# A change to a kernel

A Trainium2 kernel in Tile. Each change is traced through the code before it is run; then its result is given, and at the end why.

## The inputs

From the reference program:

~~~python
D_MODEL = 1024
BATCH = 1
SEQ = 512
DEPTH = 2
GRID_W = 64
CTX_LEN = 256
N_MIXERS = 2
N_MOD = 9
D_FF = 2816
GMLP_D_FF = 6 * D_MODEL
GMLP_HALF = GMLP_D_FF // 2
CHUNK = 128
GMLP_GROUPS = 8
HEAD_DIM = 128
N_HEADS = D_MODEL // HEAD_DIM
N_KV_HEADS = 2
Q_DIM = N_HEADS * HEAD_DIM
KV_DIM = N_KV_HEADS * HEAD_DIM
ROPE_THETA = 10000.0
Q_BLOCK = 128
LN_EPS = 1e-5
RMS_EPS = 1e-6
ALPHA = (2.0 * DEPTH) ** 0.25
BETA = (8.0 * DEPTH) ** -0.25
N_A = (DEPTH + 1) // 2
N_B = DEPTH // 2
kernel_name = "hybrid_gmlp_gqa_macaron_deepnorm_dit"
_drawn_inputs = setup_inputs
def setup_inputs(seed: int = 0) -> dict:
    key = jax.random.key(seed)
    ks = jax.random.split(key, 20)
    f32 = jnp.float32
    nrm = lambda k, shape, s: jax.random.normal(k, shape, f32) * s
    return {
        "x": nrm(ks[0], (BATCH, SEQ, D_MODEL), 1.0),
        "c": nrm(ks[1], (BATCH, D_MODEL), 1.0),
        "ctx": nrm(ks[2], (BATCH, CTX_LEN, D_MODEL), 1.0),
        "c_ctx": nrm(ks[3], (D_MODEL,), 1.0),
        "w_mod": nrm(ks[4], (DEPTH, D_MODEL, N_MOD * D_MODEL), D_MODEL ** -0.5),
        "b_mod": nrm(ks[5], (DEPTH, N_MOD * D_MODEL), 0.02),
        "ln_g": 1.0 + nrm(ks[6], (DEPTH, 3, D_MODEL), 0.02),
        "ln_b": nrm(ks[7], (DEPTH, 3, D_MODEL), 0.02),
        "ffn_w_in": nrm(ks[8], (DEPTH, 2, D_MODEL, 2 * D_FF), D_MODEL ** -0.5),
        "ffn_w_out": nrm(ks[9], (DEPTH, 2, D_FF, D_MODEL), BETA * D_FF ** -0.5),
        "gmlp_w_in": nrm(ks[10], (N_A, D_MODEL, GMLP_D_FF), D_MODEL ** -0.5),
        "gmlp_ln_g": 1.0 + nrm(ks[11], (N_A, GMLP_HALF), 0.02),
        "gmlp_ln_b": nrm(ks[12], (N_A, GMLP_HALF), 0.02),
        "gmlp_w_s": nrm(ks[13], (N_A, GMLP_GROUPS, CHUNK, CHUNK), CHUNK ** -0.5),
        "gmlp_b_s": 1.0 + nrm(ks[14], (N_A, GMLP_GROUPS, CHUNK), 0.02),
        "gmlp_w_out": nrm(ks[15], (N_A, GMLP_HALF, D_MODEL), BETA * GMLP_HALF ** -0.5),
        "attn_w_qkv": nrm(ks[16], (N_B, D_MODEL, Q_DIM + 2 * KV_DIM), D_MODEL ** -0.5),
        "attn_q_norm": 1.0 + nrm(ks[17], (N_B, HEAD_DIM), 0.02),
        "attn_k_norm": 1.0 + nrm(ks[18], (N_B, HEAD_DIM), 0.02),
        "attn_w_o": nrm(ks[19], (N_B, Q_DIM, D_MODEL), BETA * Q_DIM ** -0.5),
    }
def setup_inputs(seed=0):
    import zlib
    import numpy as np
    out = dict(_drawn_inputs(seed))
    spreads = {}
    factors = {'ctx': 6.167,
     'b_mod': 3.42,
     'gmlp_ln_g': 8.0,
     'gmlp_ln_b': 8.0,
     'gmlp_b_s': 8.0,
     'attn_q_norm': 8.0,
     'attn_k_norm': 8.0}
    for name, (base, spread) in spreads.items():
        noise = np.random.default_rng([zlib.crc32(name.encode()), seed]).standard_normal(out[name].shape)
        drawn = base * np.exp(spread * noise) if base else spread * noise
        out[name] = __import__('jax').numpy.asarray(drawn.astype(out[name].dtype))
    for name, factor in factors.items():
        out[name] = (out[name] * factor).astype(out[name].dtype)
    return out
~~~

## The kernel

This version passes the check below. Parts that the changes do not touch are left out, as marked.

~~~python
from contextlib import ExitStack, contextmanager, nullcontext
import concourse.bass as bass
import concourse.tile as tile
from concourse import bass_isa, mybir
from concourse.masks import make_identity
F32 = mybir.dt.float32
F32R = mybir.dt.float32r
AF = mybir.ActivationFunctionType
ALU = mybir.AluOpType
AX = mybir.AxisListType
P = 128
D = 1024
KD = D // P
LAT = 512
CTX = 256
NB_LAT = LAT // P
NB_CTX = CTX // P
NB = NB_LAT + NB_CTX
TOK = LAT + CTX
DEPTH = 2
N_MOD = 9
D_FF = 2816
GMLP_HALF = 3072
GMLP_CH = GMLP_HALF // P
GMLP_GROUPS = 8
HEAD_DIM = 128
N_HEADS = 8
N_KV = 2
GRID_W = 64
ALPHA = (2.0 * DEPTH) ** 0.25
LN_EPS = 1e-5
RMS_EPS = 1e-6
FFN_CHUNKS = [4, 4, 2, 4, 4, 4]
GMLP_CHUNKS = [4, 4, 4, 4, 4, 4]
W_BUFS = 10
RAW_BUFS = 6
MRAW_BUFS = 2
LATER = 2
OPEN = 4
HALF = 3
HT = HALF * P
MOD_PLAN = [
# ... lines 43 to 50 left out
    def __init__(self, tc, engine):
        self.tc, self.engine = tc, engine
    def __getattr__(self, name):
        f = getattr(self.engine, name)
        def call(*args, **kwargs):
            return self.tc.keep_in_program_order(f(*args, **kwargs))
        return call
class Backbone:
    def __init__(self, tc, io):
        self.tc, self.nc, self.io = tc, tc.nc, io
        nc = tc.nc
        self.pe, self.dve, self.act = Pinned(tc, nc.tensor), nc.vector, nc.scalar
        self.sp = Pinned(tc, nc.sync)
    def run(self):
        tc = self.tc
        with (
            tc.tile_pool(name="const", bufs=1) as self.const,
            tc.tile_pool(name="main", bufs=1) as self.main,
            tc.tile_pool(name="small", bufs=2) as self.small,
            tc.tile_pool(name="dram", bufs=1, space=bass.MemoryType.DRAM) as self.dram,
        ):
            with ExitStack() as self.psum_stack:
                self.psum_layout(0)
                self.body()
    def psum_layout(self, pairs):
        self.psum_stack.close()
        pool = self.tc.tile_pool(name=f"psum{pairs}", bufs=8 - 2 * pairs, space=bass.MemoryType.PSUM)
        self.psum, self.pairs = self.psum_stack.enter_context(pool), pairs
    def bank(self):
        return self.psum.tile([P, 512], F32, tag="ps", name="ps")
    def pair(self):
        return self.psum.tile([P, 1024], F32, tag="pp", bufs=self.pairs, name="pp")
    def box(self, name, dt=F32R):
        return self.main.tile([P, 3072], dt, tag="box", bufs=9, name=name)
    def q(self, *shape):
        return self.main.tile([P, *shape], F32, tag="q", bufs=6, name="q")
    def sm(self, shape, name, bufs=4, dt=F32):
        if shape == [P]:
            name, bufs = "s512", 3
        return self.small.tile([P, *shape], dt, tag=name, name=name, bufs=bufs)
    def mm(self, out, lhsT, rhs, start, stop, **kw):
        self.pe.matmul(out, lhsT, rhs, start=start, stop=stop, **kw)
    def tp(self, out, in_):
        n = in_.shape[0]
        self.pe.transpose(out, in_, self.ident[0:n, 0:n])
    def split(self, hi, lo, src):
        i = self.act.copy(hi, src)
        self.dve.tensor_tensor(lo, src, hi.bitcast(F32), ALU.subtract)
        return i.ins
    def rstd(self, var, n, mul=None, eps=LN_EPS):
        ve = self.sm([n], f"ve{n}")
        rs = self.sm([n], f"rs{n}")
        if mul is None:
            self.dve.tensor_scalar(ve, var, eps, None, ALU.add)
        else:
            self.dve.tensor_scalar(ve, var, mul, eps, ALU.mult, ALU.add)
        self.last_rstd = self.nc.gpsimd.tensor_tensor(rs, ve, self.mhalf[:, 0:1].to_broadcast([P, n]), ALU.pow).ins
        return rs
    def weight_order(self):
        io = self.io
        jobs = []
        def ffn(l, s, strassen=True, kernel_start=False):
            wi = io["ffn_w_in"][l, s].rearrange("(k p) f -> p k f", p=P)
            wo = io["ffn_w_out"][l, s]
            def cut(o, f, half):
                return wi[:, 4 * half : 4 * half + 4, o + f * P : o + f * P + P]
            if strassen:
                order = [(x, half) for x in range(OPEN) for half in range(2)]
                if kernel_start:
                    order.sort(key=lambda x: x[1])
                jobs.append(("u", [cut(0, f, half) for f, half in order]))
            f0 = 0
            for n in FFN_CHUNKS:
                for f in range(f0, f0 + n):
                    if strassen:
                        srcs = [cut(0, f, 0), cut(D_FF, f, 0), cut(D_FF, f, 1), cut(0, f, 1)]
                        jobs.append(("r" if f < OPEN else "s", srcs))
                    else:
                        jobs.append(("u", [cut(o, f, half) for o in (0, D_FF) for half in range(2)]))
                out(wo, f0, n)
                f0 += n
        def out(wo, f0, n):
            for half in range(2):
                s = slice(half * 512, half * 512 + 512)
                jobs.append(("u", [wo[f * P : f * P + P, s] for f in range(f0, f0 + n)]))
# ... lines 136 to 140 left out
        first = jobs.pop(0)[1]
# ... lines 142 to 167 left out
    def load_raw(self):
        while self.raw_live < RAW_BUFS and self.wsrc:
            src = self.wsrc.pop(0)
            raw = self.main.tile([P, 512], F32, tag="raw", bufs=RAW_BUFS, name="raw")
            dst = raw if len(src.shape) == 2 else raw[:, :].rearrange("p (a b) -> p a b", b=src.shape[2])
            self.sp.dma_start(dst, src)
            self.wraw.append(raw)
            self.raw_live += 1
    def take(self):
        self.load_raw()
        return self.wraw.pop(0)
    def drop(self, n):
        self.raw_live -= n
        self.load_raw()
    def sums(self):
        return self.main.tile([P, 512], F32, tag="sums", bufs=3, name="sums")
    def unit_of(self, src):
        w = self.main.tile([P, 2, 512], F32R, tag="w", bufs=W_BUFS, name="w")
        self.split(w[:, 0], w[:, 1], src)
        return w
    def units(self, jobs):
        dve = self.dve
        for kind, srcs in jobs:
            if kind == "u":
                for _ in srcs:
                    w = self.unit_of(self.take())
                    self.drop(1)
                    yield w
                continue
            g1 = self.take()
            if kind == "s":
                yield self.unit_of(g1)
            u1, u2 = self.take(), self.take()
            s1, s2 = self.sums(), self.sums()
            dve.tensor_tensor(s1, u1, u2, ALU.add)
            dve.tensor_tensor(s2, s1, g1, ALU.subtract)
            yield self.unit_of(s2)
            s3 = self.sums()
            dve.tensor_tensor(s3, g1, u1, ALU.subtract)
            w = self.unit_of(s3)
            self.drop(2)
            yield w
            yield self.unit_of(s1)
            g2 = self.take()
            if kind == "s":
                yield self.unit_of(g2)
            w = self.unit_of(u2)
            self.drop(1)
            yield w
            dve.tensor_tensor(s2, g2, s2, ALU.subtract)
            w = self.unit_of(s2)
            self.drop(1)
            yield w
    def pump(self, most=9):
        while self.wlive + self.reserve < W_BUFS and most:
            w = next(self.unit, None)
            if w is None:
                return
            self.wready.append(w)
            self.wlive += 1
            most -= 1
    def weights(self, n):
        while len(self.wready) < n:
            assert self.wlive + self.reserve < W_BUFS
            self.pump(1)
        out, self.wready = self.wready[:n], self.wready[n:]
        return out
    def release(self, n):
        self.wlive -= n
    def filler_raw(self):
        while len(self.mraw) < MRAW_BUFS and self.mseq:
            raw = self.main.tile([P, 512], F32, tag="mraw", bufs=MRAW_BUFS, name="mraw")
            self.sp.dma_start(raw, self.mseq.pop(0))
            self.mraw.append(raw)
    def next_raw(self):
        self.filler_raw()
        return self.mraw.pop(0)
    def spare(self):
        return self.main.tile([P, 512], F32, tag="mraw", bufs=MRAW_BUFS, name="spare")
    def acc(self):
        return self.main.tile([P, 512], F32, tag="acc", bufs=2, name="acc")
    def mod_unit(self, l, i):
# ... lines 250 to 252 left out
        if gate:
            self.gates[l, i] = self.dram.tile([2, D], F32, name=f"gate{l}{i}")
            for c in range(nconds):
                nc.gpsimd.dma_start(self.gates[l, i][c : c + 1, :], io["b_mod"][l, i * D : i * D + D].unsqueeze(0))
        for half in range(2):
            accs = [self.acc() for _ in range(nconds)]
            for k in range(KD):
                raw = self.next_raw()
                for c in range(nconds):
                    cs = self.cs[:, c * KD + k : c * KD + k + 1]
                    if k:
                        dve.scalar_tensor_tensor(accs[c], raw, cs, accs[c], ALU.mult, ALU.add)
                    else:
                        dve.tensor_scalar(accs[c], raw, cs, None, ALU.mult)
                self.filler_raw()
                if k % 2:
                    yield
            for c in range(nconds):
                out = self.main.tile([P, 512], F32, tag="row", bufs=2, name="row")
                nc.gpsimd.partition_all_reduce(out, accs[c], P, bass_isa.ReduceOp.add)
                if gate:
                    nc.gpsimd.dma_start(
                        self.gates[l, i][c : c + 1, half * 512 : half * 512 + 512], out[0:1, :], accum_op=ALU.add
                    )
                else:
                    self.later(lambda c=c, half=half, out=out: self.mod_column(l, c, i * KD + half * 4, out))
        self.later(lambda: self.mod_done.add((l, i)))
    def later(self, f):
        self.pending.append([LATER, f])
    def mod_column(self, l, c, j, row):
        for kk in range(4):
            junk = self.sm([P], "junk", 2)
            self.dve.scalar_tensor_tensor(
                junk, row[:, kk * P : kk * P + P], 1.0, self.ident, ALU.mult, ALU.mult,
                accum_out=self.modT[l][:, c, j + kk : j + kk + 1],
            )
        m = self.modT[l][:, c, j : j + 4]
        self.dve.tensor_tensor(m, m, self.bT[:, l, j : j + 4], ALU.add)
    def residual_srcs(self, nblocks):
        for half in range(2):
            s = slice(half * 512, half * 512 + 512)
            for b in range(nblocks):
                if self.zhat is not None:
                    yield self.zhat[b][:, s]
                elif b < NB_LAT:
                    yield self.io["x"][0, b * P : b * P + P, s]
                else:
                    yield self.io["ctx"][0, (b - NB_LAT) * P : (b - NB_LAT) * P + P, s]
    def residual_unit(self, prev, nblocks):
        rows = None
        for half in range(2):
# ... lines 304 to 310 left out
            for b in range(nblocks):
# ... lines 312 to 319 left out
                yield
    def add_to_z(self, b, half, src):
        s = slice(half * 512, half * 512 + 512)
        op = ALU.add if (b, half) in self.z_begun else ALU.bypass
        self.z_begun.add((b, half))
        self.nc.gpsimd.dma_start(self.zsum[b][:, s], src, accum_op=op)
    def begin_sublayer(self, n, l, i, nblocks, prev):
        self.z_begun = set()
        self.zsum = [self.dram.tile([P, D], F32, name=f"zsum{n}_{b}") for b in range(nblocks)]
# ... lines 329 to 334 left out
        first = 1 if (l, i + 2) in MOD_PLAN[n] else 0
# ... lines 336 to 340 left out
        self.filler = (s for u in units for s in u)
    def fill(self, n=1):
        for _ in range(n):
            with self.behind():
                for x in self.pending:
                    x[0] -= 1
                while self.pending and self.pending[0][0] < 0:
                    self.pending.pop(0)[1]()
                next(self.filler, None)
    @contextmanager
    def behind(self):
        with ExitStack() as stack:
            for i in (self.last_rstd, self.last_low):
                if i is not None:
                    stack.enter_context(self.tc.issue_after(i))
            yield
    def need(self, *units):
        for u in units:
            while u not in self.mod_done:
                self.fill()
    def load_gate(self, l, i, nblocks):
        self.need((l, i))
        gate = self.main.tile([P, 2, D], F32, tag="gate", bufs=1, name="gate")
        for c in range(2 if nblocks > NB_LAT else 1):
            self.sp.dma_start(gate[:, c], self.gates[l, i][c : c + 1, :].to_broadcast([P, D]))
        self.gate = gate
    def mod_vectors(self, l, i, nconds, prev):
        dve = self.dve
        A = self.sm([2, KD], "modA", 2)
        B = self.sm([2, KD], "modB", 2)
# ... lines 371 to 381 left out
    def new_h(self, kind, ntok=TOK):
        self.kind = kind
        if kind == "s":
            self.comb = {}
            for name in ("B11", "B21"):
                self.new_comb(name)
        else:
            self.h = [
                [self.box("h")[:, 0 : 4 * ntok].rearrange("p (k t) -> p k t", k=4) for _ in range(2)]
                for _ in range(2)
            ]
    def new_comb(self, name):
        self.comb[name] = self.box("comb")[:, :].rearrange("p (x k t) -> p x k t", x=2, k=4)
    def h_part(self, b, half):
        s = slice(b * P, b * P + P)
        if self.kind == "s":
            c = self.comb["B21" if half else "B11"]
            return c[:, 0, :, s], c[:, 1, :, s]
        return self.h[0][half][:, :, s], self.h[1][half][:, :, s]
    def hk(self, x, k):
        return self.h[x][k // 4][:, k % 4]
    def h_transposes(self, b, half):
        ps = self.bank()
        for kk in range(4):
            k = half * 4 + kk
            self.tp(ps[:, kk * P : kk * P + P], self.z[b][:, k * P : k * P + P])
        return ps
    def h_affine(self, b, half, ps, on_dve, h32):
        c = 0 if b < NB_LAT else 1
        for kk in range(4):
            k = half * 4 + kk
            s = slice(kk * P, kk * P + P)
            sc, bi = self.A[:, c, k : k + 1], self.B[:, c, k : k + 1]
            if on_dve:
                self.dve.tensor_scalar(h32[:, s], ps[:, s], sc, bi, ALU.mult, ALU.add)
            else:
                self.act.activation(h32[:, s], ps[:, s], AF.Identity, bias=bi, scale=sc)
    def h_modulate(self, *parts):
        out = []
        for b, half, ps, on_dve in parts:
# ... lines 422 to 424 left out
        lows = []
        for hi, lo, src in out:
# ... lines 427 to 431 left out
    def make_h(self, b):
        banks = [self.h_transposes(b, half) for half in range(2)]
        if self.kind == "s":
            self.combine(b, banks)
            return
        for low in self.h_modulate((b, 0, banks[0], False), (b, 1, banks[1], True)):
            self.last_low = low().ins
    def combine(self, b, banks):
        dve = self.dve
        if "T1" not in self.comb:
            for name in ("T2", "T3", "T1", "T4", "B22"):
                self.new_comb(name)
        s = slice((b - HALF) * P, (b - HALF) * P + P)
        part = lambda name, x: self.comb[name][:, x, :, s]
        cut = lambda t: t[:, :].rearrange("p (k t) -> p k t", t=P)
        h1, h2 = self.q(512), self.q(512)
        self.h_affine(b, 0, banks[0], False, h1)
        self.h_affine(b, 1, banks[1], True, h2)
        h1, h2 = cut(h1), cut(h2)
        def put(name, src):
            hi, lo = part(name, 0), part(name, 1)
            self.act.copy(hi, src)
            self.last_low = dve.tensor_tensor(lo, src, hi.bitcast(F32), ALU.subtract).ins
        t1, t2, t4 = cut(self.spare()), cut(self.spare()), cut(self.q(512))
        f32 = lambda name, x: part(name, x).bitcast(F32)
        dve.tensor_tensor(t1, h1, f32("B11", 0), ALU.subtract)
        dve.tensor_tensor(t1, t1, f32("B11", 1), ALU.subtract)
        dve.tensor_tensor(t2, h2, t1, ALU.subtract)
        put("T2", t2)
        dve.tensor_tensor(h1, h2, h1, ALU.subtract)
        put("T3", h1)
        put("T1", t1)
        dve.tensor_tensor(t4, f32("B21", 0), t2, ALU.subtract)
        dve.tensor_tensor(t4, t4, f32("B21", 1), ALU.add)
        put("T4", t4)
        put("B22", h2)
    def norm_stats(self, st):
        mv = self.sm([2], "mv")
        self.dve.bn_aggr(mv, st)
        return mv, self.rstd(mv[:, 1:2], 1)
    def norm_bias(self, mv, rs):
        nb = self.sm([1], "nb")
        self.dve.scalar_tensor_tensor(nb, mv[:, 0:1], -1.0, rs, ALU.mult, ALU.mult)
        return nb
    def products(self, ps, b, acts, ws, order=None):
        n = len(acts)
        for f in range(n):
            ahi, alo = acts[f](b)
            w = ws[f]
            self.mm(ps, ahi, w[:, 0], f == 0, False)
            self.mm(ps, ahi, w[:, 1], False, False)
            self.mm(ps, alo, w[:, 0], False, f == n - 1)
    def gated(self, b, half, ps, factor):
        s = slice(half * 512, half * 512 + 512)
        tmp = self.q(512)
        c = 0 if b < NB_LAT else 1
        self.dve.scalar_tensor_tensor(tmp, ps, factor, self.gate[:, c, s], ALU.mult, ALU.mult)
        return tmp
    def accumulate(self, b, half, acts, ws, factor):
        ps = self.bank()
        self.products(ps, b, acts, ws)
        self.add_to_z(b, half, self.gated(b, half, ps, factor))
    def close(self, b, acts, ws, factor, st):
        n = len(acts)
        banks = [self.bank(), self.bank()]
        for half in range(2):
            self.products(banks[half], b, acts, ws[half * n : half * n + n])
        def add(half):
            z = self.z[b][:, half * 512 : half * 512 + 512]
            self.dve.tensor_tensor(z, z, self.gated(b, half, banks[half], factor), ALU.add)
            self.dve.bn_stats(st[:, half], z)
        return add
    def out_proj(self, acts, factor, nblocks, end=None):
        n = len(acts)
        if end is None:
            for half in range(2):
                ws = self.weights(n)
                for b in range(nblocks):
                    self.accumulate(b, half, acts, ws, factor)
                    self.pump(1)
                    if b % 3 == 1:
                        self.fill()
                self.release(n)
                self.pump()
        else:
            ws = self.weights(2 * n)
            self.pump()
            end.run(nblocks, lambda b, st: self.close(b, acts, ws, factor, st))
            self.release(2 * n)
    def hook(self):
        if self.hooks:
            self.hooks.pop(0)()
    def product(self, ps, name, go_on=False):
        (w,) = self.weights(1)
        c = self.comb[name]
        for k in range(4):
            s = slice(k * P, k * P + P)
            first, last = not go_on and k == 0, k == 3
            kw = dict(skip_group_check=True) if go_on else {}
            self.mm(ps, w[:, 0, s], c[:, 0, k], first, False, **kw)
            self.mm(ps, w[:, 0, s], c[:, 1, k], False, False, **kw)
            self.mm(ps, w[:, 1, s], c[:, 0, k], False, last, **kw)
        self.release(1)
        self.pump(2)
    def part_bank(self):
        return self.bank()[:, 0:HT]
    def open_first(self):
        v, g = self.pieces.pop(0), self.pieces.pop(0)
        b1 = self.part_bank()
        self.product(b1, "B11")
        self.act.copy(v, b1)
        return v, g, b1
    def open_second(self, v, g, b1):
        self.product(b1, "B21", True)
        self.act.activation(g, b1, AF.Silu)
        return v, g
    def new_pieces(self):
        t = self.main.tile([P, 5, HT], F32, tag="gate", bufs=1, name="pieces")
        self.pieces = [self.acc()[:, 0:HT] for _ in range(2)] + [t[:, x] for x in range(5)] + [self.q(512)[:, 0:HT]]
    def opening(self):
        self.new_pieces()
        for _ in range(OPEN):
            t = self.open_first()
            self.hook()
            self.begun.append(self.open_second(*t))
        while self.hooks:
            self.hook()
    def tile_strassen(self, m, opened, fills):
        act, dve = self.act, self.dve
        T1, T2 = slice(0, HT), slice(HT, TOK)
        if opened is None:
            b1 = self.part_bank()
            self.product(b1, "B11")
            v = self.q(512)[:, 0:HT]
            act.copy(v, b1)
        else:
            v, g = opened
        b2, b3, b4 = self.part_bank(), self.part_bank(), self.part_bank()
        self.product(b2, "T2")
        dve.tensor_tensor(v, v, b2, ALU.add)
        self.product(b4, "T3")
        w = self.q(512)[:, 0:HT]
        dve.tensor_tensor(w, v, b4, ALU.add)
        self.product(b3, "T1")
        dve.tensor_tensor(w, w, b3, ALU.add)
        self.fill(min(fills, 1))
        if opened is None:
            self.product(b1, "B21", True)
            g = self.q(512)[:, 0:HT]
            act.activation(g, b1, AF.Silu)
        self.product(b4, "T4", True)
        c = self.q(512)[:, 0:HT]
        dve.tensor_tensor(c, v, b4, ALU.add)
        dve.tensor_tensor(g, g, c, ALU.mult)
        self.split(m[:, 0, T1], m[:, 1, T1], g)
        self.product(b3, "B22", True)
        dve.tensor_tensor(v, v, b3, ALU.add)
        act.activation(v, v, AF.Silu)
        dve.tensor_tensor(v, v, w, ALU.mult)
        self.split(m[:, 0, T2], m[:, 1, T2], v)
    def act_of(self, m):
        return lambda b: (m[:, 0, b * P : b * P + P], m[:, 1, b * P : b * P + P])
    def acts_places(self, n, ntok):
        per = 3072 // (2 * ntok)
        for x in range(n):
            if x % per == 0:
                box = self.box("acts")
            o = (x % per) * 2 * ntok
            yield box[:, o : o + 2 * ntok].rearrange("p (x t) -> p x t", x=2)
    def ffn(self, l, i, nblocks, end):
        if self.hooks:
            self.opening()
        for ci, size in enumerate(FFN_CHUNKS):
            last = ci == len(FFN_CHUNKS) - 1
            acts = []
            for f, m in enumerate(self.acts_places(size, TOK)):
                fills = 2 if (l, i, ci) == (0, 0, 0) else 0 if last and f == size - 1 else 1
                self.tile_strassen(m, self.begun.pop(0) if self.begun else None, fills)
                self.fill(max(fills - 1, 0))
                acts.append(self.act_of(m))
            if ci == 0:
                self.load_gate(l, i + 2, nblocks)
            self.out_proj(acts, 0.5, nblocks, end if last else None)
    def in_proj(self, out, ws, cols, first=True, last=True):
        for x, w in enumerate(ws):
            for kk in range(4):
                k = 4 * x + kk
                s = slice(kk * P, kk * P + P)
                self.mm(out, w[:, 0, s], self.hk(0, k)[:, cols], k == 0, False)
                self.mm(out, w[:, 0, s], self.hk(1, k)[:, cols], False, False)
                self.mm(out, w[:, 1, s], self.hk(0, k)[:, cols], False, k == KD - 1)
    def opening_latent(self):
        ws = [self.weights(4) for _ in range(2)]
        banks = [[self.bank(), self.bank()] for _ in range(2)]
        early, late = slice(0, 2 * P), slice(2 * P, LAT)
        def part(n, cols):
            for x in range(2):
                self.in_proj(banks[n][x][:, cols], ws[n][2 * x : 2 * x + 2], cols)
        part(0, early)
        self.hook()
        part(1, early)
        part(0, late)
        yield banks[0]
        self.release(4)
        self.pump()
        part(1, late)
        yield banks[1]
        self.release(4)
        self.pump()
    def tiles_latent(self):
        if self.hooks:
            yield from self.opening_latent()
        while True:
            banks = [self.bank(), self.bank()]
            for ps in banks:
                self.in_proj(ps, self.weights(2), slice(0, LAT))
                self.release(2)
                self.pump()
            yield banks
    def ffn_latent(self, l, i, nblocks, end):
        tiles = self.tiles_latent()
        for ci, size in enumerate(FFN_CHUNKS):
# ... lines 654 to 668 left out
    def token_proj(self, blocks, evacuate, fills=1, between=None):
        banks = {}
        def part(w, k, b):
            s = slice(b * P, b * P + P)
            hh, hl = self.hk(0, k)[:, s], self.hk(1, k)[:, s]
            self.mm(banks[b], hh, w[:, 0], k == 0, False)
            self.mm(banks[b], hh, w[:, 1], False, False)
            self.mm(banks[b], hl, w[:, 0], False, k == KD - 1)
        if self.hooks:
            groups = [blocks[:2], blocks[2:4], blocks[4:]]
        elif between is not None:
            groups = [blocks[:3], blocks[3:]]
            self.hooks = [between]
        else:
            groups = [blocks]
        if len(groups) > 1:
            ws = self.weights(KD)
        for group in groups:
            for b in group:
                banks[b] = self.bank()
            for k in range(KD):
                w = ws[k] if len(groups) > 1 else self.weights(1)[0]
                for b in group:
                    part(w, k, b)
                    if k == KD - 1:
                        evacuate(b, banks[b])
                if group is groups[-1]:
                    self.release(1)
                    if k < KD - 1:
                        self.pump(2)
                        if k % 2:
                            self.fill(fills)
            self.hook()
        self.pump(2)
    def gmlp(self, l, i, nblocks, end):
        nc, io, dve, act = self.nc, self.io, self.dve, self.act
        CC = GMLP_HALF // 512
        spill = [self.dram.tile([TOK, 512], F32, name=f"v_spill{cc}") for cc in range(CC)]
        vst = [self.const.tile([P, CC, 6], F32, name=f"vst{b}") for b in range(NB)]
        kept = self.main.tile([P, 4, P], F32, tag="sums", bufs=3, name="w_sR")
        def group(g):
# ... lines 710 to 712 left out
            self.sp.dma_start(bs, io["gmlp_b_s"][0, g].unsqueeze(0).to_broadcast([P, P]))
            yield
            ps = self.bank()
            self.tp(ps[:, 0:P], wg)
            wT = self.main.tile([P, 2, P], F32R, tag="sums", bufs=3, name="w_sT")
            self.split(wT[:, 0], wT[:, 1], ps[:, 0:P])
            yield
            ps = self.bank()
            self.mm(ps[:, 0 : 2 * P], self.ones, wT, True, True)
            dve.tensor_copy(r, ps[:, 0:P])
            dve.tensor_tensor(r, r, ps[:, P : 2 * P], ALU.add)
            yield wT, r, bs
        for cc in range(CC):
            def evacuate(b, ps):
                v = self.q(512)
                act.activation(v, ps, AF.Gelu)
                dve.bn_stats(vst[b][:, cc], v)
                nc.gpsimd.dma_start(spill[cc][b * P : b * P + P, :], v)
# ... lines 731 to 741 left out
        def fetch(j):
            if j < GMLP_CH:
                vr = vbox[:, j % 4]
                src = spill[j // 4][:, (j % 4) * P : (j % 4) * P + P].rearrange("(b p) c -> p b c", p=P)
                self.sp.dma_start(vr, src)
                vraw.append((j, vr))
        def normed(on_act=NB):
            j, vr = vraw.pop(0)
            for b in range(NB):
                n, r = nb[:, b : b + 1], rs[:, b : b + 1]
                if b < on_act:
                    act.activation(vr[:, b], vr[:, b], AF.Identity, bias=n, scale=r)
                else:
                    dve.tensor_scalar(vr[:, b], vr[:, b], r, n, ALU.mult, ALU.add)
            m = nbox[:, j % 2]
            self.last_split = self.split(m[:, 0], m[:, 1], vr)
            return m
        fetch(0)
        fetch(1)
        var = self.const.tile([P, NB], F32, name="v_var")
        mean = self.const.tile([P, NB], F32, name="v_mean")
# ... lines 763 to 768 left out
        nb = self.const.tile([P, NB], F32, name="v_nb")
        dve.scalar_tensor_tensor(nb, mean, -1.0, rs, ALU.mult, ALU.mult)
        def spatial(vn, wT):
            mix = []
            for bb in range(NB // 2):
                ps = self.bank()
                for h in range(2):
                    b = 2 * bb + h
                    o = ps[:, h * 2 * P : (h + 1) * 2 * P]
                    self.mm(o, vn[:, 0, b], wT, True, False)
                    self.mm(o, vn[:, 1, b], wT, False, True)
                mix.append(ps)
            return mix
        def project():
            ws = self.weights(2)
            banks = [self.part_bank(), self.part_bank()]
            for x, ps in enumerate(banks):
                self.in_proj(ps, ws, slice(x * HT, x * HT + HT))
            self.release(2)
            return banks
# ... lines 789 to 837 left out
    def rms(self, x, nh, gain):
        ss = self.sm([nh], f"ss{nh}")
        for h in range(nh):
            junk = self.sm([P], "junk", 2)
            self.act.activation(junk, x[:, h], AF.Square, accum_out=ss[:, h : h + 1])
        rs = self.rstd(ss, nh, mul=1.0 / HEAD_DIM, eps=RMS_EPS)
        for h in range(nh):
            self.dve.scalar_tensor_tensor(x[:, h], x[:, h], rs[:, h : h + 1], gain, ALU.mult, ALU.mult)
    def rope(self, x, nh, b, dve):
        t = self.rope_t[:, b]
        cos = t[:, 0].unsqueeze(1).to_broadcast([P, nh, 64])
        sin = t[:, 1].unsqueeze(1).to_broadcast([P, nh, 64])
        x1, x2 = x[:, :, 0:64], x[:, :, 64:128]
        w = self.q(2, nh, 64)
        dve.tensor_tensor(w[:, 0], x2, sin, ALU.mult)
        dve.tensor_tensor(w[:, 1], x1, sin, ALU.mult)
        dve.tensor_tensor(x1, x1, cos, ALU.mult)
        dve.tensor_tensor(x2, x2, cos, ALU.mult)
        dve.tensor_tensor(x1, x1, w[:, 0], ALU.subtract)
        dve.tensor_tensor(x2, x2, w[:, 1], ALU.add)
    def transposed(self, src, dst):
        n = len(src)
        ps = self.bank()
        for x in range(n):
            self.tp(ps[:, x * P : x * P + P], src[x])
        view = ps[:, 0 : n * P].rearrange("p (n t) -> p n t", t=P)
        return lambda: self.split(dst[0], dst[1], view)
    def attention(self, l, i, nblocks, end):
# ... lines 866 to 870 left out
        def kv_out(b, ps):
            act.copy(ks[:, b], ps[:, 0:256])
            for h in range(N_KV):
                self.split(vv[:, h, 0, b], vv[:, h, 1, b], ps[:, 256 + h * P : 256 + h * P + P])
# ... lines 875 to 886 left out
        def q_proj(half, **kw):
            self.token_proj(
                range(NB_LAT),
                lambda b, ps: act.copy(q_tok[half][b], ps[:, :].rearrange("p (h d) -> p h d", d=P)),
                1,
                **kw,
            )
        def q_norm(half, b):
            q = q_tok[half][b]
            self.rms(q, 4, self.qk_gain[:, 0])
            self.rope(q, 4, b, nc.gpsimd if half else dve)
        def new_qT(half, p):
            box = self.box("qT")
            qT[half, p] = box[:, 0:2048].rearrange("p (x h t) -> p x h t", x=2, h=4)
            boxes.append(box)
            o_t[len(boxes) - 1] = box[:, 2048:3072].rearrange("p (x t) -> p x t", x=2)
        def q_transposed(half, b):
            o = slice((b % 2) * P, (b % 2) * P + P)
            dst = [qT[half, b // 2][:, x, :, o] for x in range(2)]
            for h in range(4):
                qT_of[4 * half + h, b] = [d[:, h] for d in dst]
            self.transposed([q_tok[half][b][:, h] for h in range(4)], dst)()
        def k_transposed(x):
            for b0 in (0, 3):
                self.transposed(
                    [ks[:, b, x * P : x * P + P] for b in range(b0, b0 + 3)],
                    [
                        kT[:, x, t, b0 * P : (b0 + 3) * P].rearrange("p (n t) -> p n t", t=P)
                        for t in range(2)
                    ],
                )()
# ... lines 918 to 924 left out
        def scores(n):
            h, b = units[n]
            qh, ql = qT_of[h, b]
            k = kT[:, h // 4]
            sc = self.pair()
            for c in (slice(0, 512), slice(512, TOK)):
                self.mm(sc[:, c], qh, k[:, 0, c], True, False)
                self.mm(sc[:, c], qh, k[:, 1, c], False, False)
                self.mm(sc[:, c], ql, k[:, 0, c], False, True)
            nm = self.sm([1], "nm")
            dve.tensor_reduce(nm, sc[:, 0:TOK], AX.X, ALU.max, negate=True)
            return n, sc, nm
        def softmax(n, sc, nm):
            p = pring[:, (n + 2) % 4]
            su = self.sm([1], "su")
            act.activation(p, sc[:, 0:TOK], AF.Exp, bias=nm, accum_out=su)
            dve.reciprocal(su, su)
            act.mul(p, p, su)
            return p
        GROUPS = ((0, 4), (4, NB))
        def probs(n, p):
            o = slice((n % 2) * P, (n % 2) * P + P)
            return [
                self.transposed(
                    [p[:, t * P : t * P + P] for t in range(t0, t1)],
                    [pT[(n // 2) % 2][:, x, t0:t1, o] for x in range(2)],
                )
                for t0, t1 in GROUPS
            ]
# ... lines 954 to 971 left out
        def outputs(kv):
            return [
                lambda b, o=o_t[4 * kv + h]: (o[:, 0, b * P : b * P + P], o[:, 1, b * P : b * P + P])
                for h in range(4)
            ]
        def first_scores():
            for x in range(2):
                k_transposed(x)
            for b in range(2):
                q_transposed(0, b)
            for n in range(AHEAD):
                state[n] = softmax(*scores(n))
        AHEAD, PAIRS = 3, 2
# ... lines 985 to 990 left out
        ws = [self.main.tile([P, 2, 4, P], F32, tag="w", bufs=W_BUFS, name="q_tok") for _ in range(2)]
# ... lines 992 to 1001 left out
        queue = []
        def step():
            if queue and next(queue[0], self) is self:
                queue.pop(0)
                step()
# ... lines 1007 to 1038 left out
        def closing(b, st):
            if b == 1:
                while queue:
                    step()
            return self.close(b, outputs(1), wo, 1.0, st)
        end.run(NB_LAT, closing)
        self.release(8)
    def setup(self):
        nc, io, const = self.nc, self.io, self.const
        self.ident = const.tile([P, P], F32, name="ident")
        make_identity(nc, self.ident)
        one = const.tile([P, 1], F32, name="one")
        nc.gpsimd.memset(one, 1.0)
        self.mhalf = const.tile([P, 1], F32, name="mhalf")
        nc.gpsimd.memset(self.mhalf, -0.5)
        self.cs = const.tile([P, 2 * KD], F32, name="cs")
        self.modT = [const.tile([P, 2, N_MOD * KD], F32, name=f"modT{l}") for l in range(DEPTH)]
        self.lnT = const.tile([P, 2, DEPTH * 3 * KD], F32, name="lnT")
        self.sguT = const.tile([P, 2 * GMLP_CH], F32, name="sguT")
        self.qk_gain = const.tile([P, 2, P], F32, name="qk_gain")
        self.ones = const.tile([P, P], F32R, name="ones")
        self.bT = const.tile([P, DEPTH, N_MOD * KD], F32, name="bT")
        steps = [
            self.columns(self.cs, [io["c"][0], io["c_ctx"]], AF.Silu),
            self.columns(self.bT[:, 0], [io["b_mod"][0]]),
        ]
        self.dve.tensor_copy(self.ones, one[:, :].to_broadcast([P, P]))
        for f in steps:
            f()
        self.csr = const.tile([P, KD, 4], F32R, name="csr")
        cs = self.cs[:, :].rearrange("p (c k) -> p k c", k=KD)
        self.last_split = self.split(self.csr[:, :, 0:2], self.csr[:, :, 2:4], cs)
# ... lines 1071 to 1077 left out
        def finish():
            ps = self.bank()
            self.tp(ps[:, 0:n], rows[0:n, :])
            if func is None:
                self.dve.tensor_copy(dst, ps[:, 0:n])
            else:
                self.act.activation(dst, ps[:, 0:n], func)
# ... lines 1085 to 1105 left out
    def start(self):
        io, act, dve = self.io, self.act, self.dve
        Q = D // 4
        self.new_h("s")
        A = self.A = self.sm([2, KD], "modA", 2)
        B = self.B = self.modT[0][:, :, 0:KD]
# ... lines 1112 to 1151 left out
            def finish():
                for x, ps in enumerate(banks):
                    k = 2 * q + x
                    h32 = self.q(512)[:, 0:HT]
                    sc, bi = A[:, 0, k : k + 1], B[:, 0, k : k + 1]
                    if x == 0:
                        act.activation(h32, ps[:, 0:HT], AF.Identity, bias=bi, scale=sc)
                    else:
                        dve.tensor_scalar(h32, ps[:, 0:HT], sc, bi, ALU.mult, ALU.add)
                    c = self.comb["B11" if k < 4 else "B21"]
                    self.split(c[:, 0, k % 4], c[:, 1, k % 4], h32)
# ... lines 1163 to 1167 left out
        for q in range(4):
# ... lines 1169 to 1172 left out
            if q == 1:
                for b in range(HALF, NB):
                    src = io["x"][0, b * P : b * P + P] if b < NB_LAT else io["ctx"][0, (b - NB_LAT) * P : (b - NB_LAT) * P + P]
                    self.last_load = self.nc.gpsimd.dma_start(self.z[b], src).ins
            if q:
                opened.append(self.open_first())
        for _ in range(OPEN - len(opened)):
# ... lines 1180 to 1185 left out
    def new_z(self, nblocks):
        self.z = []
        for b in range(nblocks):
            if b % HALF == 0:
                box = self.box("z", F32)
            self.z.append(box[:, (b % HALF) * D : (b % HALF) * D + D])
    def body(self):
        self.weight_order()
        self.mseq, self.mraw, self.pending, self.hooks, self.begun = [], [], [], [], []
        self.mod_done, self.gates, self.zhat = set(), {}, None
        self.last_rstd = self.last_low = None
        self.setup()
        self.start()
        plan = [
            (self.ffn, 0, 0, NB, "s"),
            (self.gmlp, 0, 3, NB, "c"),
            (self.ffn, 0, 6, NB, "s"),
            (self.ffn, 1, 0, NB, "s"),
# ... lines 1204 to 1207 left out
        for n, (f, l, i, nblocks, _) in enumerate(plan):
            self.begin_sublayer(n, l, i, nblocks, prev)
            end = End(self, n, l, i // 3, plan[n + 1] if n + 1 < len(plan) else None)
            f(l, i, nblocks, end)
            prev = (l, i // 3)
class End:
    def __init__(self, k, n, l, j, nxt):
        self.k, self.n, self.l, self.j, self.nxt = k, n, l, j, nxt
    def begin(self, nblocks):
        k = self.k
        for _ in k.filler:
# ... lines 1219 to 1233 left out
        k.zhat = [k.dram.tile([P, D], F32, name=f"zhat{self.n}_{b}") for b in range(blocks)]
        self.early = HALF if kind == "s" else NB_LAT
    def run(self, nblocks, close):
        self.begin(nblocks)
        (self.last if self.nxt is None else self.inner)(nblocks, close)
    def inner(self, nblocks, close):
        k = self.k
        lows = []
# ... lines 1242 to 1271 left out
        k.hooks = [lambda b=b: k.make_h(b) for b in range(made, nblocks)]
    def last(self, nblocks, close):
        k = self.k
        late = None
# ... lines 1276 to 1285 left out
            def late(b=b, rs=rs, nb=nb):
                cut = 512 if b < nblocks - 1 else 768
                for eng, s in ((k.dve, slice(0, cut)), (k.nc.gpsimd, slice(cut, D))):
                    z = k.z[b][:, s]
                    if b == nblocks - 1 and eng is k.dve:
                        eng.tensor_scalar(z, z, rs, nb, ALU.mult, ALU.add)
                    else:
                        k.act.activation(z, z, AF.Identity, bias=nb, scale=rs)
                    eng.tensor_tensor(z, z, self.g[:, s], ALU.mult)
                    eng.tensor_tensor(z, z, self.b[:, s], ALU.add)
                    k.sp.dma_start(k.io["out"][0, b * P : b * P + P, s], z)
        late()
def backbone(tc, io):
    Backbone(tc, io).run()
_INS = [
# ... lines 1301 to 1304 left out
def rope_table():
    import numpy as np
    quarter = HEAD_DIM // 4
    freqs = (10000.0 ** (-np.arange(quarter, dtype=np.float32) / np.float32(quarter))).astype(np.float32)
    t = np.arange(LAT)
    rows, cols = (t // GRID_W).astype(np.float32), (t % GRID_W).astype(np.float32)
    ang = np.concatenate([rows[:, None] * freqs, cols[:, None] * freqs], axis=1)
    return np.ascontiguousarray(np.stack([np.cos(ang), np.sin(ang)], axis=1).astype(np.float32))
def kernel(**inputs):
# ... lines 1314 to 1318 left out
    for name in _INS + ["rope"]:
        a = rope_table() if name == "rope" else np.ascontiguousarray(inputs[name])
        arrays[f"in_{name}_dram"] = a
        io[name] = nc.dram_tensor(
            f"in_{name}_dram", a.shape, mybir.dt.from_np(a.dtype), kind="ExternalInput"
        ).ap()
    io["out"] = nc.dram_tensor("out_0_dram", (1, LAT, D), F32, kind="ExternalOutput").ap()
# ... lines 1326 to 1330 left out
~~~

## The check

Each version is built for the chip and then run in the instruction-level simulator with its race detector on. The run must end, and the outputs must be finite and agree with the reference within bounds. A version can fail by a data race, a semaphore race, a deadlock, NaN or inf, wrong values, a read of memory that it has not written, or a refusal by the build. The simulator fills memory that was never written with NaN and refuses most reads of bytes that still belong to an earlier tile. Tile gives a tile its slot at its first write; tiles of one tag take their slots in the order in which the code first writes them, while other ready work may be reordered; a deadlock over slots is found when the kernel is built.

## Change 1, to the kernel above

~~~diff
--- before.py
+++ after.py
@@ -97,6 +97,18 @@
         i = self.act.copy(hi, src)
         self.dve.tensor_tensor(lo, src, hi.bitcast(F32), ALU.subtract)
         return i.ins
+    def split_later(self, hi, lo, src, key=None):
+        self.act.copy(hi, src)
+        self.lows.append((key, lambda: self.dve.tensor_tensor(lo, src, hi.bitcast(F32), ALU.subtract)))
+    def flush(self):
+        lows, self.lows = self.lows, []
+        for _, f in lows:
+            f()
+    def slot(self, post, n=1, fills=0):
+        self.flush()
+        self.pump(n)
+        self.fill(fills)
+        post()
     def rstd(self, var, n, mul=None, eps=LN_EPS):
         ve = self.sm([n], f"ve{n}")
         rs = self.sm([n], f"rs{n}")
@@ -183,7 +195,9 @@
         return self.main.tile([P, 512], F32, tag="sums", bufs=3, name="sums")
     def unit_of(self, src):
         w = self.main.tile([P, 2, 512], F32R, tag="w", bufs=W_BUFS, name="w")
-        self.split(w[:, 0], w[:, 1], src)
+        self.split_later(w[:, 0], w[:, 1], src, w)
+        if not self.slots:
+            self.flush()
         return w
     def units(self, jobs):
         dve = self.dve
@@ -231,6 +245,8 @@
             assert self.wlive + self.reserve < W_BUFS
             self.pump(1)
         out, self.wready = self.wready[:n], self.wready[n:]
+        if any(key is w for key, _ in self.lows for w in out):
+            self.flush()
         return out
     def release(self, n):
         self.wlive -= n
@@ -265,8 +281,7 @@
                     else:
                         dve.tensor_scalar(accs[c], raw, cs, None, ALU.mult)
                 self.filler_raw()
-                if k % 2:
-                    yield
+                yield
             for c in range(nconds):
                 out = self.main.tile([P, 512], F32, tag="row", bufs=2, name="row")
                 nc.gpsimd.partition_all_reduce(out, accs[c], P, bass_isa.ReduceOp.add)
@@ -487,10 +502,10 @@
         c = 0 if b < NB_LAT else 1
         self.dve.scalar_tensor_tensor(tmp, ps, factor, self.gate[:, c, s], ALU.mult, ALU.mult)
         return tmp
-    def accumulate(self, b, half, acts, ws, factor):
+    def accumulate(self, b, half, acts, ws, factor, fills=0):
         ps = self.bank()
         self.products(ps, b, acts, ws)
-        self.add_to_z(b, half, self.gated(b, half, ps, factor))
+        self.slot(lambda: self.add_to_z(b, half, self.gated(b, half, ps, factor)), 1, fills)
     def close(self, b, acts, ws, factor, st):
         n = len(acts)
         banks = [self.bank(), self.bank()]
@@ -503,16 +518,15 @@
         return add
     def out_proj(self, acts, factor, nblocks, end=None):
         n = len(acts)
+        if end is not None:
+            self.flush()
         if end is None:
             for half in range(2):
                 ws = self.weights(n)
                 for b in range(nblocks):
-                    self.accumulate(b, half, acts, ws, factor)
-                    self.pump(1)
-                    if b % 3 == 1:
-                        self.fill()
+                    self.accumulate(b, half, acts, ws, factor, int(b % 3 < 2))
                 self.release(n)
-                self.pump()
+                self.pump(9 if not self.slots else 1)
         else:
             ws = self.weights(2 * n)
             self.pump()
@@ -531,8 +545,9 @@
             self.mm(ps, w[:, 0, s], c[:, 0, k], first, False, **kw)
             self.mm(ps, w[:, 0, s], c[:, 1, k], False, False, **kw)
             self.mm(ps, w[:, 1, s], c[:, 0, k], False, last, **kw)
-        self.release(1)
-        self.pump(2)
+        if not self.slots:
+            self.release(1)
+            self.pump(2)
     def part_bank(self):
         return self.bank()[:, 0:HT]
     def open_first(self):
@@ -559,36 +574,37 @@
     def tile_strassen(self, m, opened, fills):
         act, dve = self.act, self.dve
         T1, T2 = slice(0, HT), slice(HT, TOK)
+        temp = lambda: self.q(512)[:, 0:HT]
+        def step(ps, name, post, go_on=False, fills=0):
+            self.product(ps, name, go_on)
+            self.slot(post, 2, fills)
+            self.release(1)
+        add = lambda out, a, b: dve.tensor_tensor(out, a, b, ALU.add)
         if opened is None:
-            b1 = self.part_bank()
-            self.product(b1, "B11")
-            v = self.q(512)[:, 0:HT]
-            act.copy(v, b1)
+            b1, v = self.part_bank(), temp()
+            step(b1, "B11", lambda: act.copy(v, b1))
         else:
             v, g = opened
         b2, b3, b4 = self.part_bank(), self.part_bank(), self.part_bank()
-        self.product(b2, "T2")
-        dve.tensor_tensor(v, v, b2, ALU.add)
-        self.product(b4, "T3")
-        w = self.q(512)[:, 0:HT]
-        dve.tensor_tensor(w, v, b4, ALU.add)
-        self.product(b3, "T1")
-        dve.tensor_tensor(w, w, b3, ALU.add)
-        self.fill(min(fills, 1))
+        step(b2, "T2", lambda: add(v, v, b2))
+        w = temp()
+        step(b4, "T3", lambda: add(w, v, b4), fills=fills > 0)
+        step(b3, "T1", lambda: add(w, w, b3), fills=fills > 2)
         if opened is None:
-            self.product(b1, "B21", True)
-            g = self.q(512)[:, 0:HT]
-            act.activation(g, b1, AF.Silu)
-        self.product(b4, "T4", True)
-        c = self.q(512)[:, 0:HT]
-        dve.tensor_tensor(c, v, b4, ALU.add)
-        dve.tensor_tensor(g, g, c, ALU.mult)
-        self.split(m[:, 0, T1], m[:, 1, T1], g)
-        self.product(b3, "B22", True)
-        dve.tensor_tensor(v, v, b3, ALU.add)
-        act.activation(v, v, AF.Silu)
-        dve.tensor_tensor(v, v, w, ALU.mult)
-        self.split(m[:, 0, T2], m[:, 1, T2], v)
+            g = temp()
+            step(b1, "B21", lambda: act.activation(g, b1, AF.Silu), True, fills > 1)
+        c = temp()
+        def first():
+            add(c, v, b4)
+            dve.tensor_tensor(g, g, c, ALU.mult)
+            self.split_later(m[:, 0, T1], m[:, 1, T1], g)
+        step(b4, "T4", first, True, fills > 3)
+        def second():
+            add(v, v, b3)
+            act.activation(v, v, AF.Silu)
+            dve.tensor_tensor(v, v, w, ALU.mult)
+            self.split_later(m[:, 0, T2], m[:, 1, T2], v)
+        step(b3, "B22", second, True)
     def act_of(self, m):
         return lambda b: (m[:, 0, b * P : b * P + P], m[:, 1, b * P : b * P + P])
     def acts_places(self, n, ntok):
@@ -601,17 +617,24 @@
     def ffn(self, l, i, nblocks, end):
         if self.hooks:
             self.opening()
+        self.pin(True)
         for ci, size in enumerate(FFN_CHUNKS):
             last = ci == len(FFN_CHUNKS) - 1
             acts = []
             for f, m in enumerate(self.acts_places(size, TOK)):
-                fills = 2 if (l, i, ci) == (0, 0, 0) else 0 if last and f == size - 1 else 1
+                fills = 4 if (l, i, ci) == (0, 0, 0) else 0 if last and f == size - 1 else 2
                 self.tile_strassen(m, self.begun.pop(0) if self.begun else None, fills)
-                self.fill(max(fills - 1, 0))
                 acts.append(self.act_of(m))
             if ci == 0:
                 self.load_gate(l, i + 2, nblocks)
+            if last:
+                self.pin(False)
             self.out_proj(acts, 0.5, nblocks, end if last else None)
+    def pin(self, on):
+        self.flush()
+        self.slots = on
+        self.dve = Pinned(self.tc, self.nc.vector) if on else self.nc.vector
+        self.act = Pinned(self.tc, self.nc.scalar) if on else self.nc.scalar
     def in_proj(self, out, ws, cols, first=True, last=True):
         for x, w in enumerate(ws):
             for kk in range(4):
@@ -696,8 +719,7 @@
                     self.release(1)
                     if k < KD - 1:
                         self.pump(2)
-                        if k % 2:
-                            self.fill(fills)
+                        self.fill(fills)
             self.hook()
         self.pump(2)
     def gmlp(self, l, i, nblocks, end):
@@ -1194,6 +1216,7 @@
         self.mseq, self.mraw, self.pending, self.hooks, self.begun = [], [], [], [], []
         self.mod_done, self.gates, self.zhat = set(), {}, None
         self.last_rstd = self.last_low = None
+        self.lows, self.slots = [], False
         self.setup()
         self.start()
         plan = [
~~~

### Trace

1. The diff, hunk by hunk.
 - `split_later`, `flush`, `slot`: the ACT high copy is issued at once. The DVE low subtract is kept in `self.lows` until a flush.
 - `unit_of`: the low of a "w" tile is deferred while `self.slots` is set.
 - `weights`: flushes if a tile it hands out has a pending low.
 - `mod_unit`: yields after every k, so 8 per half instead of 4.
 - `accumulate`, `out_proj`: the evacuation runs through `slot`, and `pump(1)` replaces `pump()` in slot mode.
 - `product`: `release` and `pump` move to the caller in slot mode.
 - `tile_strassen`: each step is product, flush, pump(2), fill, post, release. Tags "q", "ps", "w".
 - `ffn`, `pin`: `self.dve` and `self.act` become `Pinned` for the sublayer's tiles. Fills become 4 or 2.
 - `token_proj`: a fill at every k but the last, in the last group. `body`: sets `lows` and `slots`.

2. New names. `self.lows, self.slots = [], False` precedes `self.setup()`, so `unit_of` in `start` finds both. `fills > 0` is a bool, which `range` accepts. The lambdas over `b1`, `b2`, `w`, `c` run inside the same call, before any rebinding.

3. Does a matmul read a "w" low half before it is traced? `weights` tests `key is w` over the tiles returned and flushes all lows before `product` issues. Closed by `if any(key is w for key, _ in self.lows for w in out): self.flush()`.

4. Does a matmul read an m low half before it is traced? `first` for T1 (columns 0 to 383) runs in the T4 slot; its low goes out at the B22 slot's flush. `second` for T2 (384 to 767) leaves its low pending. In `out_proj`, b=0 reads columns 0 to 127, which are T1; its slot flushes before b=3 reads column 384. In the last chunk `pin(False)` flushes first. The order holds.

5. Can the in-place `dve.tensor_tensor(s2, g2, s2, ALU.subtract)` be traced before the deferred low of the old s2? Four units (kind "r") or five (kind "s") lie between. A slot pumps at most 2 and flushes first; `weights(1)` on an empty list flushes after one pump. In `out_proj` the units pumped by `weights(4)` are "u" units. The old low is always flushed earlier.

6. Slots of "w". In steady state wlive is 9 on entry to a slot (one current, eight ready); one pump makes 10, and the release after post returns 9. The next new tile reuses a slot whose matmuls are already issued. No cycle, taking `reserve` as zero here; its assignment is not printed.

7. Can a raw DMA waiting for a deferred low block the DMA that an earlier DVE instruction needs? In a slot, fill's mraw tile was loaded two fills earlier, ahead of the newest raw DMA, and the low is flushed at the next slot. `load_gate` calls `need`, which fills repeatedly without a flush. At that point the nine ready units are the eight out units and the "s" unit of g1 of tile 4; g1's raw is not dropped yet, so no raw DMA waits on its low. This closes on that count.

8. The gate DMA: tag "gate" has bufs=1 and was held by `pieces`. Tile 3 uses `t[:, 4]` as v, and `second`'s low reading it is pending. The DMA waits for that low. The next slot (b=0) flushes before any DVE instruction that needs a later SP DMA. It gets through.

9. Tag "acc", bufs=2. `new_pieces` takes both slots: `[self.acc()[:, 0:HT] for _ in range(2)]`, and these come first in `self.pieces`, so the first `open_first` pops them as v and g. With the openings appended in order, tile 0 of chunk 0 has v and g in the two acc slots. Their last accesses are in tile 0: `first` reads g, `second` writes and reads v, and `second`'s low reads v after that.

10. What does the first fill write? For (0,0,0) fills is 4, so tile 0's T3 step does `slot(post, 2, True)`: flush, pump, fill, then post. A fresh `mod_unit` runs `accs = [self.acc() for _ in range(nconds)]` and at k=0 `dve.tensor_scalar(accs[c], raw, cs, None, ALU.mult)`, the first write and so the request for a slot. Both slots belong to tile 0's v and g until tile 0 ends.

11. Was this harmless before? There `self.dve` was plain `nc.vector`: the fill's instruction could wait while the tile's adds were scheduled past it. Now `self.dve = Pinned(self.tc, self.nc.vector)` is set by `self.pin(True)` before the first tile. The generator body starts at its first `next`, inside that fill, so a `dve` taken from `self.dve` is pinned. The assignment is in the omitted lines of `mod_unit`; the printed methods with a bare `dve` take it that way.

12. The cycle. DVE program order: the fill's write of accs[0], then post `add(w, v, b4)`, then T1, T4 and B22 posts and the low. The write needs an acc slot; the slot needs those later instructions; they are kept behind the write. No other engine can break this.

13. Is the gate unit the first filler unit? `load_gate` at the end of chunk 0 needs (0,2), and nothing before sublayer 0 has a filler, so it belongs to this sublayer's plan. `first = 1 if (l, i + 2) in MOD_PLAN[n] else 0` then appears to put one mod unit ahead of the residual unit. The list itself is omitted. If the residual unit led, its twelve yields would cover tile 0 and the cycle would not form there.

14. PSUM banks: eight "ps" banks. An opened tile takes b2, b3, b4; an unopened one takes b1 too. Each `post` follows its product in order, and the second products on b1, b3 and b4 follow the first post in trace order, so Tile orders these accesses. The Trainium skill's PSUM page says that hardware allows a synchronised read of a partial sum mid-group; here each first product also ends with stop set (`last`) before its bank is read, and the second products pass `skip_group_check=True`. Nothing fails here.

15. Weighing. Deferred lows, weight slots and the gate box close. The remaining fault is the acc tag: a pinned DVE write at tile 0's T3 step wanting a slot that only later pinned DVE instructions free. It would be met on every schedule, at the build, given the two omitted details named in steps 11 and 13. The forecast is a deadlock over slots.

Verdict before the run: it deadlocks (chance of passing: 30 in 100).

### Result

The version deadlocked.

~~~text
DeadlockException: Deadlock detected!
Tile s512_1390 (needed by I-1391, InstDMACopy from kernel.py::1098) is waiting for a slot of tag 's512' (without tag= or offset=, a tile's tag is its name) of pool 'small' (bufs=3); all of that tag's slots are held by s512_1375, s512_1377, s512_1387.
Tile mraw_924 (needed by I-925, InstDMACopy from kernel.py::256) is waiting for a slot of tag 'mraw' (without tag= or offset=, a tile's tag is its name) of pool 'main' (bufs=2); all of that tag's slots are held by mraw_918, mraw_920.
Tile acc_916 (needed by I-922, InstTensorScalarPtr from kernel.py::56) is waiting for a slot of tag 'acc' (without tag= or offset=, a tile's tag is its name) of pool 'main' (bufs=2); all of that tag's slots are held by acc_119, acc_120.
Tile raw_992 (needed by I-993, InstDMACopy from kernel.py::185) is waiting for a slot of tag 'raw' (without tag= or offset=, a tile's tag is its name) of pool 'main' (bufs=6); all of that tag's slots are held by raw_691, raw_693, raw_810, raw_868, raw_944, raw_946.
Tile sums_1035 (needed by I-1037, InstTensorTensor from kernel.py::216) is waiting for a slot of tag 'sums' (without tag= or offset=, a tile's tag is its name) of pool 'main' (bufs=3); all of that tag's slots are held by sums_907, sums_908, sums_940.
If the tiles on a line above must be live at the same time, raise bufs= for their tag or give some of them another tag.
  line 1349, in kernel: with tile.TileContext(nc) as tc:
~~~

## Trying a fix

Steps 9, 10 and 12 found it: `acc_119` and `acc_120` are tile 0's v and g, and `acc_916` is the filler's accumulator, whose pinned write I-922 precedes tile 0's last uses. A repair must let the first opened tile finish before any fill.

~~~diff
--- before.py
+++ after.py
@@ -624,4 +624,6 @@
             for f, m in enumerate(self.acts_places(size, TOK)):
                 fills = 4 if (l, i, ci) == (0, 0, 0) else 0 if last and f == size - 1 else 2
+                if len(self.begun) == OPEN:
+                    fills = 0
                 self.tile_strassen(m, self.begun.pop(0) if self.begun else None, fills)
                 acts.append(self.act_of(m))
~~~

The first fill moves to tile 1's T3 slot, after that tile's T2 slot has flushed the last low reading v, so both acc slots come free. The same line covers later sublayers that open four tiles. At T3 the pump drops no raw tile, so the first mraw loads stay clear. `need` must make up three more fills before the gate; the left-out filler units could hide another pinned cycle, which keeps the odds moderate. Chance of passing: 66 in 100.

The patched version passed the check.

The pass confirms that holding fills back in the first opened tile cures the slot cycle; the patched version was not run on a chip. The tile gives up its fills: three in sublayer (0,0), left to later fills or `need`. The try's "must let the first opened tile finish before any fill" is too strong: `new_pieces` could instead give v and g slots of another tag, if there is room for them.

## Why change 1 failed

The rule comes from code and message: a pinned instruction cannot wait for a slot freed only by later instructions pinned on the same engine. In the kernel before the change the same pieces held "acc", but `self.dve` was plain `nc.vector`, so the scheduler could pass the waiting write.

On a chip. The build stops while the instructions are being ordered, so no program exists and nothing reaches a chip.

The trace in hindsight. Steps 9 to 12 reached the real cause, and the patched version bears them out.

Step 5 is false in one count: "Four units (kind "r") or five (kind "s") lie between". After the first s2 unit come s3, s1 and u2, so three for "r"; with g2, four for "s". Its closure survives, since flushes still precede the in-place subtract.

Step 9 is false in one detail, "Their last accesses are in tile 0", and step 10 repeats it with "until tile 0 ends". `second` runs after the flush of the B22 slot, so its low, which reads v, goes out only at the flush in tile 1's first slot. That is later still on the pinned engine, so the cycle stands; the patched version's first fill, in tile 1's T3 slot, comes after that flush.

Step 7's "loaded two fills earlier" holds only in steady state. `mraw_918` and `mraw_920` are numbered between `acc_916` and `I-922`, so the first fill requested its own raw tiles.

Step 11's "the printed methods with a bare `dve` take it that way" misses `rope`, which receives `dve` as an argument; the cycle does not turn on it.

Steps 11 and 13 rested on left-out lines of `mod_unit`, `begin_sublayer` and the plan. The result settles both doubts: the write was issued through `Pinned`, and a unit using "acc" was reached while the pieces still held the slots.

To carry over. When a change pins an engine to program order, check each pinned first write to a tag against the tiles already holding all its slots: if the last accesses of those tiles come later on the same pinned engine, or wait for an instruction that does, the build deadlocks. Filler work moved between the steps of a tile deserves this check first.
